# A change to a kernel

A Trainium2 kernel in Tile. Each change is traced through the code before it is run; then its result is given, and at the end why.

## The inputs

From the reference program:

~~~python
D_MODEL = 1024
BATCH = 1
SEQ = 256
DEPTH = 4
N_MIXERS = 3
HD = 64
H_MIX = 12
H_MEM = 4
MIX_W = H_MIX * HD
MEM_W = H_MEM * HD
N_MEM = 256
D_FF = 2816
ROPE_THETA = 10000.0
EPS = 1e-6
NEG = -1e30
FORCE = 1e9
RET_H = 6
RET_DK = 64
RET_DV = 128
RET_CHUNK = 128
DSA_H = 12
IDX_H = 8
IDX_D = 64
DSA_TOPK_MAX = 256
Q_BLK = 128
NSA_H = 12
NSA_G = 4
CMP_L = 32
CMP_S = 16
SLC_L = 64
SLC_N_MAX = 16
WIN = 512
SLC_Q_BLK = 16
N_A = (DEPTH + 2) // 3
N_B = (DEPTH + 1) // 3
N_C = DEPTH // 3
RET_SIZES = [RET_H * RET_DK, RET_H * RET_DK, RET_H * RET_DV, RET_H * RET_DV, MEM_W]
DSA_SIZES = [DSA_H * HD, HD, HD, IDX_H * IDX_D, IDX_D, IDX_H, MEM_W]
NSA_SIZES = [NSA_H * HD] + [NSA_G * HD] * 6 + [NSA_H * 3, MEM_W]
RET_COLS = sum(RET_SIZES)
DSA_COLS = sum(DSA_SIZES)
NSA_COLS = sum(NSA_SIZES)
kernel_name = 'hybrid_interleaved_retention_dsa_nsa_macaron'
_drawn_inputs = setup_inputs
def setup_inputs(seed: int = 0) -> dict:
    key = jax.random.key(seed)
    ks = jax.random.split(key, 24)
    f32 = jnp.float32
    def nrm(k, shape, fan_in):
        return jax.random.normal(k, shape, f32) * (fan_in ** -0.5)
    def gain(k, shape):
        return 1.0 + 0.05 * jax.random.normal(k, shape, f32)
    return {
        'x': jax.random.normal(ks[0], (BATCH, SEQ, D_MODEL), f32),
        'mem': jax.random.normal(ks[1], (BATCH, N_MEM, D_MODEL), f32),
        'ffn_norm': gain(ks[2], (DEPTH, 2, D_MODEL)),
        'ffn_w_gate': nrm(ks[3], (DEPTH, 2, D_MODEL, D_FF), D_MODEL),
        'ffn_w_up': nrm(ks[4], (DEPTH, 2, D_MODEL, D_FF), D_MODEL),
        'ffn_w_down': nrm(ks[5], (DEPTH, 2, D_FF, D_MODEL), D_FF),
        'mix_norm': gain(ks[6], (DEPTH, D_MODEL)),
        'w_out': nrm(ks[7], (DEPTH, MIX_W + MEM_W, D_MODEL), MIX_W + MEM_W),
        'mem_norm': gain(ks[8], (DEPTH, D_MODEL)),
        'mem_w_kv': nrm(ks[9], (DEPTH, D_MODEL, 2 * MEM_W), D_MODEL),
        'mem_qn': gain(ks[10], (DEPTH, HD)),
        'mem_kn': gain(ks[11], (DEPTH, HD)),
        'ret_w_in': nrm(ks[12], (N_A, D_MODEL, RET_COLS), D_MODEL),
        'dsa_w_in': nrm(ks[13], (N_B, D_MODEL, DSA_COLS), D_MODEL),
        'dsa_qn': gain(ks[14], (N_B, HD)),
        'dsa_kn': gain(ks[15], (N_B, HD)),
        'nsa_w_in': nrm(ks[16], (N_C, D_MODEL, NSA_COLS), D_MODEL),
        'nsa_qn': gain(ks[17], (N_C, HD)),
        'nsa_kn': gain(ks[18], (N_C, 3, HD)),
        'nsa_cmp_pos_k': 0.1 * jax.random.normal(ks[19], (N_C, CMP_L, HD), f32),
        'nsa_cmp_pos_v': 0.1 * jax.random.normal(ks[20], (N_C, CMP_L, HD), f32),
        'nsa_cmp_wk': nrm(ks[21], (N_C, CMP_L, HD, HD), CMP_L * HD),
        'nsa_cmp_wv': nrm(ks[22], (N_C, CMP_L, HD, HD), CMP_L * HD),
    }
def setup_inputs(seed=0):
    import zlib
    import numpy as np
    out = dict(_drawn_inputs(seed))
    spreads = {}
    factors = {'mem_norm': 4.438,
     'mem_qn': 5.937,
     'mem_kn': 6.04,
     'dsa_qn': 5.957,
     'dsa_kn': 6.41,
     'nsa_qn': 6.382,
     'nsa_kn': 6.835,
     'nsa_cmp_pos_k': 5.347}
    for name, (base, spread) in spreads.items():
        noise = np.random.default_rng([zlib.crc32(name.encode()), seed]).standard_normal(out[name].shape)
        drawn = base * np.exp(spread * noise) if base else spread * noise
        out[name] = __import__('jax').numpy.asarray(drawn.astype(out[name].dtype))
    for name, factor in factors.items():
        out[name] = (out[name] * factor).astype(out[name].dtype)
    return out
~~~

## The kernel

This version passes the check below. Parts that the changes do not touch are left out, as marked.

~~~python
from contextlib import ExitStack
import numpy as np
import concourse.bass as bass
import concourse.tile as tile
from concourse import mybir
F32 = mybir.dt.float32
F32R = mybir.dt.float32r
BF = mybir.dt.bfloat16
AF = mybir.ActivationFunctionType
OP = mybir.AluOpType
AX = mybir.AxisListType
PSUM = bass.MemoryType.PSUM
DEPTH = 4
NEG = -1.0e30
GONE = -3.0e38
EPS = 1e-6
FFN_ORDER = [("g", 0), ("g", 1), ("g", 2), ("g", 3), ("d", 0), ("g", 4), ("g", 5), ("d", 1),
             ("g", 6), ("g", 7), ("d", 2), ("g", 8), ("g", 9), ("d", 3), ("g", 10), ("d", 5), ("d", 4)]
C_CS, C_TRI, C_GI, C_DK, C_CM, C_ANY, C_CCS, C_BM = 0, 256, 384, 390, 396, 524, 525, 653
C_N = 657
B_ID, B_NEG, B_TRI, B_CMP = 0, 128, 256, 512
B_N = 542
def constants():
    f = np.zeros((128, C_N), np.float32)
    inv = np.float32(10000.0) ** (-np.arange(32, dtype=np.float32) / np.float32(32))
    def cs(pos):
        ang = (pos.astype(np.float32)[:, None] * inv[None, :]).astype(np.float64)
        c, s = np.cos(ang), np.sin(ang)
        return np.concatenate([c, c, -s, s], axis=1)
# ... lines 30 to 33 left out
    f[:60, C_BM:C_BM + 4] = np.tile(np.arange(4), 15)[:, None] == np.arange(4)
# ... lines 35 to 42 left out
    b[:, B_NEG:B_NEG + 128] = np.eye(128) * NEG
    b[:, B_TRI + 128:B_TRI + 256] = p[None, :] > p[:, None]
    for t in range(2):
        b[:, B_CMP + 15 * t:B_CMP + 15 * t + 15] = (31 + 16 * np.arange(15))[None, :] > (p + 128 * t)[:, None]
    return f, b.astype(mybir.dt.np(BF))
HALVES = 9
WAIT = {"rq": 2, "rk": 3, "mq": 1, "dq": 1, "ik": 3, "dk": 4, "iq": 1, "nk": 3, "h": 2, "mkv": 4, "m0": 2, "m1": 1,
        "z": 1, "ck": 3, "cv": 4, "cw": 1, "g": 1}
WARM = 9
A1, A2, A4 = 12, 13, 9
BANKS = {"A": ("A", 4), "B": ("B", 2), "C": ("C", 2)}
CHUNK_DECAY = [float(np.exp(128 * np.log(1.0 - 2.0 ** (-5.0 - h)))) for h in range(6)]
class Net:
    def __init__(self, ctx, tc, a, layers):
        self.tc, self.nc, self.a = tc, tc.nc, a
        self.layers = layers
        def pool(name, **k):
            return ctx.enter_context(tc.tile_pool(name=name, bufs=1, **k))
        self.cp, self.wp, self.ap, self.sp = pool("const"), pool("weights"), pool("act"), pool("small")
        self.ps = pool("psum", space=PSUM)
        self.units, self.raw, self.parts = [], {}, {}
        self.n_fetch = self.n_split = 0
        self.seq, self.due, self.queue, self.rate, self.memkv = [], [], [[], []], 1, {}
        self.st, self.splits = [{}, {}], []
        self.plan()
    def t4(self, shape, name, dt=F32):
        return self.ap.tile(shape, dt, name=name, tag="a4", bufs=A4)
    def t2(self, shape, name, dt=F32):
        return self.ap.tile(shape, dt, name=name, tag="a2", bufs=A2)
    def t1(self, shape, name, dt=F32):
        return self.ap.tile(shape, dt, name=name, tag="a1", bufs=A1)
    def ts(self, n, name):
        if n <= 16:
            return self.sp.tile([128, n], F32, name=name, tag="s16", bufs=40)
        return self.sp.tile([128, n], F32, name=name, tag="s60", bufs=5)
    def bank(self, name, kind):
        tag, bufs = BANKS[kind]
        return self.ps.tile([128, 512], F32, name=name, tag=tag, bufs=bufs)
    def pA(self, name):
        return [self.bank(f"{name}{b}", "A") for b in range(2)]
    def pB(self, name):
        return self.bank(name, "B")
    def pC(self, name):
        return self.bank(name, "C").rearrange("p (a b) -> p a b", a=4)
    def plan(self):
        a = self.a
        def ffn(i, j):
            for kind, u in FFN_ORDER:
                if kind == "g":
                    self.units.append(("w", [a["gu"][i, j, u, 0], a["gu"][i, j, u, 1]], None))
                elif u < 5:
                    self.units.append(("w", [a["dn"][i, j, 2 * u], a["dn"][i, j, 2 * u + 1]], None))
                else:
                    self.units.append(("w", [a["dn"][i, j, 10]], None))
        def memory(i):
            self.units.append(("w", [a["memT"]], None))
            self.units.append(("w", [a["mkv"][i, 0], a["mkv"][i, 1]], i))
            self.seq.append((len(self.units) - 2, 2))
        def both(n):
            self.seq += [(n, 0), (n, 1)]
        for j, i in enumerate(self.layers):
            n = len(self.units)
            ffn(i, 0)
            for u in range(n, len(self.units)):
                both(u)
            if j == 0:
                memory(i)
            kind = i % 3
            names = {0: ["ret"] * 5, 1: ["dsa0", "dsa1", "dsa2", "dsa2"],
                     2: ["nsa0", "nsa1", "nsa2", "nsa0", "nsa0", "nsa3"]}[kind]
            seen = {}
            for n in names:
                u = seen[n] = seen.get(n, -1) + 1
                w = a[n]
                idx = (i // 3, u) if n == "ret" else (u,)
                self.units.append(("w", [w[idx + (0,)], w[idx + (1,)]], None))
                both(len(self.units) - 1)
            if j + 1 < len(self.layers):
                memory(self.layers[j + 1])
            for u in range(2):
                self.units.append(("w", [a["wout"][i, u, 0], a["wout"][i, u, 1]], None))
            n = len(self.units)
            self.seq += [(n - 2, 0), (n - 1, 0), (n - 2, 1), (n - 1, 1)]
            ffn(i, 1)
            for u in range(n, len(self.units)):
                both(u)
    def fetch(self):
# ... lines 130 to 134 left out
        for ap in self.units[u][1]:
            n = ap.shape[1]
            r = self.wp.tile([128, n], F32, name="raw", tag="raw", bufs=3)
# ... lines 138 to 143 left out
    def split(self):
# ... lines 145 to 148 left out
        self.parts[u] = []
        gain = self.units[u][2]
        def quarter(b, r, q):
            n = r.shape[1]
            hi = self.wp.tile([128, n // 2], F32R, name="hi", tag="hi", bufs=HALVES)
            lo = self.wp.tile([128, n // 2], F32R, name="lo", tag="lo", bufs=HALVES)
# ... lines 155 to 169 left out
    def split_some(self, n, upto=-1):
        while self.splits and (n > 0 or self.splits[0][0] <= upto):
            self.splits.pop(0)[1]()
            n -= 1
    def advance(self):
        self.fetch()
        self.split()
    def mm3(self, out, ah, al, bh, bl, start, stop):
        mm = self.nc.tensor.matmul
        mm(out, ah, bh, start=start, stop=False)
        mm(out, ah, bl, start=False, stop=False)
        mm(out, al, bh, start=False, stop=stop)
    def project(self, out, s, u, order=range(8)):
        pr = self.parts[u]
        n = pr[0][0].shape[1] // 2
        order = list(order)
        for i, k in enumerate(order):
            wh, wl = pr[k // 2]
            c = slice(k % 2 * n, k % 2 * n + n)
            self.mm3(out[:, :n], s[0][:, k], s[1][:, k], wh[:, c], wl[:, c], i == 0, i == len(order) - 1)
            if i == 3:
                self.tick()
        return n
    def tick(self):
        due, self.due = self.due, []
        for n, fn in due:
            if n <= 1:
                fn()
            else:
                self.due.append((n - 1, fn))
        self.split_some(1 if len(self.splits) < 9 else 2)
        for q in self.queue:
            for _ in range(self.rate):
                if q:
                    q.pop(0)()
    def later(self, n, fn):
        self.due.append((n, fn))
    def flush(self, t):
        due, self.due = self.due, []
        for _, fn in due:
            fn()
        while self.queue[t]:
            self.queue[t].pop(0)()
    def rsqrt(self, ss, n, mul, add, name, rows=128):
        nc = self.nc
        m = self.ts(n, name + "_m")
        nc.gpsimd.tensor_scalar(m[:rows], ss, mul, add, op0=OP.mult, op1=OP.add)
        r = self.ts(n, name)
        nc.gpsimd.tensor_tensor(r[:rows], m[:rows], self.neghalf[:rows, :n], op=OP.pow)
        return r
    def norm_half(self, t, g, b, st):
        nc = self.nc
        if b == 0:
            st["s"] = (self.ap.tile([128, 8, 128], F32R, name=f"sh{t}", bufs=1),
                       self.ap.tile([128, 8, 128], F32R, name=f"sl{t}", bufs=1))
# ... lines 225 to 235 left out
    def norm_stats(self, t, st):
        nc = self.nc
        scr = self.t4([128, 1024], "scr")
        ss = self.ts(1, "ss")
        nc.scalar.activation(scr, self.X[t], AF.Square, accum_out=ss)
        r = self.rsqrt(ss, 1, 1.0 / 1024, EPS, "rstd")
        rh = self.ts(1, "rh")
        nc.gpsimd.tensor_scalar(rh, r, 0.5, None, op0=OP.mult)
        r2 = self.ts(1, "r2")
        nc.gpsimd.tensor_tensor(r2, r, r, op=OP.mult)
        st["n"] = (st["s"], r, rh, r2)
    def rope(self, dst, src, cs, heads, name, dup=0):
        nc = self.nc
        c, s = cs
        n = heads * 64
        a = (self.t2 if n > 256 else self.t1)([128, heads, 64], name + "_a")
        b = (self.t2 if n > 256 else self.t1)([128, heads, 64], name + "_b")
        shp = [128, heads, 64]
        v = src.rearrange("p (h d) -> p h d", d=64)
        bc = lambda x, w: x[:, None, :].to_broadcast([128, heads, w])
        nc.vector.tensor_mul(a, v, bc(c, 64))
        nc.vector.tensor_mul(b[:, :, :32], v[:, :, 32:], bc(s[:, :32], 32))
        nc.vector.tensor_mul(b[:, :, 32:], v[:, :, :32], bc(s[:, 32:], 32))
        return a, b
    def head_sq(self, src, heads, scale, name):
        nc = self.nc
        n = heads * 64
        sq = (self.t2 if n > 256 else self.t1)([128, heads, 64], name + "_sq")
        nc.scalar.activation(sq.rearrange("p h d -> p (h d)"), src, AF.Square, scale=scale)
        ss = self.ts(heads, name + "_ss")
        nc.vector.tensor_reduce(ss, sq, axis=AX.X, op=OP.add)
        return ss
    def turn(self, dst, srcs, eng, rows=128):
        nc = self.nc
        p = self.pC("pT")
        for k, s in enumerate(srcs):
            nc.tensor.transpose(p[:, k, :rows], s, self.ident[:rows, :rows])
        if eng == "act":
            nc.scalar.activation(dst, p[:, :len(srcs), :rows], AF.Copy)
        else:
            nc.vector.tensor_copy(dst, p[:, :len(srcs), :rows])
    def group(self, nk, heads, mask, scale, values, out, name):
        nc = self.nc
        nh = len(heads)
        m = nh // 2
        nch = nk // 128
        k = {}
        def weights():
            S = k["S"] = self.pA(name + "_s")
            Sv = [x[:, :m * nk].rearrange("p (m k) -> p m k", k=nk) for x in S]
            for b in range(2):
                if mask is not None:
                    n = mask.shape[1]
                    nc.tensor.matmul(Sv[b][:, :, nk - n:], self.cb[:, B_NEG:B_NEG + 128],
                                     mask[:, None, :].to_broadcast([128, m, n]), start=True, stop=True)
                for h in range(b, nh, 2):
                    nc.tensor.matmul(Sv[b][:, h // 2], heads[h][0](), heads[h][1], start=mask is None, stop=True,
                                     skip_group_check=mask is not None)
            mx = self.ts(nh, "mx")
            nb = self.ts(nh, "nb")
            swap = lambda x: x.rearrange("p (m b) -> p b m", b=2)
            P = k["P"] = self.t4([128, nh, nk], name + "_p")
            for b in range(2):
                nc.vector.tensor_reduce(swap(mx)[:, b], Sv[b], axis=AX.X, op=OP.max)
                nc.vector.scalar_tensor_tensor(swap(nb)[:, b], swap(mx)[:, b], -1.0, swap(scale)[:, b],
                                               op0=OP.mult, op1=OP.mult)
                for h in range(b, nh, 2):
                    nc.scalar.activation(P[:, h], Sv[b][:, h // 2], AF.Exp, bias=nb[:, h:h + 1],
                                         scale=scale[:, h:h + 1])
        def products():
            P = k["P"]
            items = [(h, c) for b in range(2) for h in range(b, nh, 2) for c in range(nch)]
            O = k["S"][0][:, :nh * 65].rearrange("p (h d) -> p h d", d=65)
            for g in range(0, len(items), 4):
                it = items[g:g + 4]
                PT = self.t2([128, 4, 128], name + "_pt")
                self.turn(PT[:, :len(it)], [P[:, h, c * 128:(c + 1) * 128] for h, c in it],
                          "act" if (g // 4) % 2 else "dve")
                for j, (h, c) in enumerate(it):
                    nc.tensor.matmul(O[:, h], PT[:, j], values(c, h), start=c == 0, stop=c == nch - 1)
            den = self.ts(nh, "den")
            nc.vector.reciprocal(den, O[:, :, 64])
            out(O, den)
        return weights, products
    def push_groups(self, t, groups):
        q = self.queue[t]
        for i, (w, p) in enumerate(groups):
            q.append(w)
            if i:
                q.append(groups[i - 1][1])
        q.append(groups[-1][1])
    def y_turn(self, t, ops, y, ks):
        nc = self.nc
        if not ops:
            ops["s"] = (self.ap.tile([128, 8, 128], F32R, name=f"sh{t}", bufs=1),
                        self.ap.tile([128, 8, 128], F32R, name=f"sl{t}", bufs=1))
        st = ops["s"]
        p = self.pC("pT")
        for i, k in enumerate(ks):
            nc.tensor.transpose(p[:, i], y[:, k * 128:(k + 1) * 128], self.ident)
        i = 0
        while i < len(ks):
            j = i + 1
            while j < len(ks) and ks[j] == ks[j - 1] + 1:
                j += 1
            d = slice(ks[i], ks[i] + j - i)
            nc.scalar.activation(st[0][:, d], p[:, i:j], AF.Copy)
            nc.vector.tensor_sub(st[1][:, d], p[:, i:j], st[0][:, d].bitcast(F32))
            i = j
    def mem_chain(self):
        for i in self.layers:
            um = yield
            self.mem_kv(i, um, um + 1)
    def mem_kv(self, i, um, uw):
        nc = self.nc
        mh, ml = zip(*self.parts[um])
        kT = self.t2([128, 2, 256], "mkT")
        V = self.t2([128, 2, 4, 65], "mV")
# ... lines 354 to 356 left out
            def __init__(self, tiles, c):
                self.t, self.c = [x.rearrange("p (k m) -> p k m", k=4) for x in tiles], c
            def __getitem__(self, key):
                return self.t[key[1] // 4][:, key[1] % 4, self.c]
        for m in range(2):
# ... lines 362 to 375 left out
            nc.gpsimd.tensor_tensor(k1, k0, rk[:, :, None].to_broadcast([128, 4, 64]), op=OP.mult)
            def turn(k1=k1, c=c):
                pt = self.pC("pT")
                for j in range(2):
                    nc.tensor.transpose(pt[:, j], k1[:, 2 * j:2 * j + 2].rearrange("p h d -> p (h d)"), self.ident)
                nc.scalar.activation(kT[:, :, c], pt[:, :2], AF.Copy, scale=self.mqk[:, i:i + 1])
            self.later(WAIT["mkv"], turn)
            self.tick()
    def mem_query(self, t, i, src, r, y):
        nc = self.nc
        q = self.t1([128, 256], "mq")
        nc.scalar.activation(q, src, AF.Copy, scale=r)
        ss = self.head_sq(src, 4, r, "mq")
        sc = self.rsqrt(ss, 4, 1.0, 64 * EPS, "msc")
        qT = self.t1([128, 2, 128], "mqT")
        self.later(WAIT["mq"], lambda: self.turn(qT, [q[:, :128], q[:, 128:]], "dve"))
        kT, V = self.memkv[i]
        e = lambda h: slice(h % 2 * 64, h % 2 * 64 + 64)
        heads = [(lambda h=h: qT[e(h), h // 2], kT[e(h), h // 2]) for h in range(4)]
        def out(O, den):
            nc.vector.tensor_mul(y[:, 768:].rearrange("p (h d) -> p h d", d=64), O[:, :, :64],
                                 den[:, :, None].to_broadcast([128, 4, 64]))
        return self.group(256, heads, None, sc, lambda c, h: V[:, c, h], out, "mem")
    def retention(self, t, ops, i, nrm):
        nc, L = self.nc, self.L
# ... lines 401 to 403 left out
        que = self.queue[t]
# ... lines 405 to 413 left out
        flat = lambda x: x.rearrange("p h d -> p (h d)")
# ... lines 415 to 423 left out
        qT = self.t2([128, 3, 128], "rqT")
# ... lines 425 to 428 left out
        mem = self.mem_query(t, i, p[:, 256:], r, y)
# ... lines 430 to 433 left out
        kT = self.t2([128, 3, 128], "rkT")
        self.later(WAIT["rk"], lambda: self.turn(kT, [flat(kd[:, 2 * j:2 * j + 2]) for j in range(3)], "act"))
        A = self.t4([128, 2, 3, 128], "rA")
        def inner():
            S = self.pA("rs")
            for b in range(2):
                for h in range(b, 6, 2):
                    e = slice(h % 2 * 64, h % 2 * 64 + 64)
                    nc.tensor.matmul(S[b][:, h // 2 * 128:h // 2 * 128 + 128], kT[e, h // 2], qT[e, h // 2],
                                     start=True, stop=True)
                nc.vector.tensor_mul(A[:, b], S[b][:, :384].rearrange("p (m k) -> p m k", k=128),
                                     cst[:, None, C_TRI:C_TRI + 128].to_broadcast([128, 3, 128]))
# ... lines 446 to 461 left out
        def outer():
            O = self.pA("ro")
# ... lines 464 to 467 left out
                    nc.tensor.matmul(Ov(h), qT[e, h // 2], L["state"][e, h // 2], start=True, stop=False)
# ... lines 469 to 500 left out
        nc.scalar.activation(th, p, AF.Tanh, scale=rh)
        nc.vector.scalar_tensor_tensor(sg[:, 256:], th, 1.0, p, op0=OP.add, op1=OP.mult)
        def last():
            nc.vector.tensor_mul(y[:, 256:768], onf[:, 256:], sg[:, 256:])
            self.y_turn(t, ops, y, [2, 3, 4, 5])
        que += [lambda: self.y_turn(t, ops, y, [6, 7, 0, 1]), last]
    def queries(self, t, p, r, cs, sc, z, qT):
        nc = self.nc
        ss = self.head_sq(p[:, :384], 6, r, "dq")
        rq = self.rsqrt(ss, 6, 1.0, 64 * EPS, "dq")
        nc.gpsimd.tensor_scalar(sc[:, 6 * z:6 * z + 6], rq, r, None, op0=OP.mult)
        q = self.t2([128, 6, 64], "dq")
        a, b = self.rope(None, p[:, :384], cs, 6, "dq")
        nc.vector.tensor_add(q, a, b)
        qt = self.t2([128, 3, 128], "dqT")
        qT.append(qt)
        flat = lambda x: x.rearrange("p h d -> p (h d)")
        self.later(WAIT["dq"], lambda: self.turn(qt, [flat(q[:, 2 * j:2 * j + 2]) for j in range(3)], "act"))
    def dsa(self, t, ops, i, nrm):
        nc, L = self.nc, self.L
        s, r, rh, r2 = nrm
        que = self.queue[t]
        nk = 128 * (t + 1)
        y = self.t4([128, 1024], f"y{t}")
        flat = lambda x: x.rearrange("p h d -> p (h d)")
# ... lines 526 to 539 left out
        ss = self.head_sq(p[:, 64:128], 1, r, "dk")
        rk = self.rsqrt(ss, 1, 1.0 / 64, EPS, "drk")
        rr = self.ts(1, "drr")
        nc.gpsimd.tensor_tensor(rr, rk, r, op=OP.mult)
# ... lines 544 to 547 left out
        nc.gpsimd.tensor_scalar(k, ab(k0), rr, None, op0=OP.mult)
# ... lines 549 to 551 left out
        mem = self.mem_query(t, i, p[:, 200:456], r, y)
# ... lines 553 to 569 left out
        def score(h0):
            S = self.pA("is")
# ... lines 572 to 582 left out
        def select():
            for _ in range(8):
                m8 = self.ts(8, "m8")
                nc.vector.max(m8, acc[:, :nk])
                nc.vector.match_replace(acc[:, :nk], in_to_replace=m8, in_values=acc[:, :nk], imm_value=GONE)
            nc.vector.scalar_tensor_tensor(unsel[:, :nk], acc[:, :nk], GONE,
                                           self.cb[:, B_TRI + 256 - nk:B_TRI + 256],
                                           op0=OP.not_equal, op1=OP.max)
        que += [lambda: score(0), lambda: score(4), select]
        mask = unsel[:, :nk]
        sc = self.ts(12, "dsc")
        qT = []
# ... lines 595 to 599 left out
        steps = [[0, 1, 2, 3], [4, 5, 6, 7], [8, 9, 10, 11]] if t else [list(range(6)), list(range(6, 12))]
        groups = []
        e = lambda h: slice(h % 2 * 64, h % 2 * 64 + 64)
        for hs in steps:
            heads = [(lambda h=h: qT[h // 6][e(h), h % 6 // 2], L["kT"][e(h), :nk]) for h in hs]
            def out(O, den, hs=hs):
                nc.vector.tensor_mul(
                    y[:, hs[0] * 64:hs[-1] * 64 + 64].rearrange("p (h d) -> p h d", d=64), O[:, :, :64],
                    den[:, :, None].to_broadcast([128, len(hs), 64]))
                self.y_turn(t, ops, y, list(range(hs[0] // 2, hs[-1] // 2 + 1)))
            groups.append(self.group(nk, heads, mask, sc[:, hs[0]:hs[-1] + 1], lambda c, h: L["v"][:, c], out, "dsa"))
        que.append(lambda: self.y_turn(t, ops, y, [6, 7]))
        self.push_groups(t, groups)
    def nsa(self, t, ops, i, nrm):
        nc, L = self.nc, self.L
        s, r, rh, r2 = nrm
        que = self.queue[t]
        nk = 128 * (t + 1)
        nb = 15 if t else 7
        nr = 4 * nb
        y = self.t4([128, 1024], f"y{t}")
        flat = lambda x: x.rearrange("p h d -> p (h d)")
        cst = self.cf
        sc = self.ts(12, "nsc")
        qT = []
        Q = lambda h: qT[h // 6][h % 2 * 64:h % 2 * 64 + 64, h % 6 // 2]
        u = yield
        if t == 0:
            L["z"] = [self.t4([128, 16, 15, 4], f"z{c}") for c in "kv"]
            L["cw"] = self.wp.tile([128, 2048], F32, name="raw", tag="raw", bufs=3)
            nc.sync.dma_start(L["cw"], self.a["cw"])
            L["ckT"] = self.ts(60, "ckT")
            L["bd"] = self.t1([128, 4, 64], "bd")
        ckT, bd = L["ckT"], L["bd"]
        cw = L["cw"].rearrange("p (c l e) -> p c l e", c=2, l=16)
        p = self.pB("p2")
        self.project(p, s, u)
        kc = self.t4([128, 2, 4, 2, 64], "kc")
        for c in range(2):
            nc.scalar.activation(kc[:, c], p[:, 256 * c:256 * c + 256].rearrange("p (g o d) -> p g o d", g=4, o=1)
                                 .to_broadcast([128, 4, 2, 64]), AF.Copy, scale=r)
        W = {}
        def blocks(c):
            pt = self.pC("pT")
            for g in range(4):
                nc.tensor.transpose(pt[:, g], kc[:, c, g].rearrange("p a d -> p (a d)"), self.ident)
            for l2 in range(2):
                e = slice(64 * l2, 64 * l2 + 64)
                for half in range(2):
                    m0 = 1 if (half and not t) else 0
                    m1 = 7 if (t and not half) else 8
                    n0 = m0 + 8 * t - half
                    n = m1 - m0
                    src = pt[e].rearrange("p g (m l o) -> p l m g o", l=8, o=2)[:, :, m0:m1, :, l2]
                    pos = self.cpos[c][e, 8 * half:8 * half + 8]
                    nc.vector.tensor_tensor(
                        L["z"][c][e, 8 * half:8 * half + 8, n0:n0 + n], src,
                        pos[:, :, None, None].to_broadcast([64, 8, n, 4]), op=OP.add)
        def conv(c, kv):
            pc = self.pC("pT").rearrange("p a b -> p (a b)")
            for lp in range(16):
                nc.tensor.matmul(pc[:60, :64], L["z"][c][:, lp].rearrange("p n g -> p (n g)"), cw[:, c, lp],
                                 start=lp == 0, stop=lp == 15)
            nc.scalar.activation(kv, pc[:60, :64], AF.Copy)
        def compress_k():
            cm = self.t2([128, 512], "cm")[:60]
            kv, sq, ka, kb, kk = cm[:, :64], cm[:, 128:192], cm[:, 192:256], cm[:, 256:320], cm[:, 320:448]
# ... lines 667 to 676 left out
            nc.vector.tensor_scalar(kk.rearrange("p (a d) -> p a d", a=2),
                                    ka[:, None, :].to_broadcast([60, 2, 64]), rc[:60], None, op0=OP.mult)
        def compress_v():
            vv = self.t1([128, 64], "cv")[:60]
            conv(1, vv)
            nc.vector.tensor_mul(bd[:60], vv[:, None, :].to_broadcast([60, 4, 64]),
                                 cst[:60, C_BM:C_BM + 4, None].to_broadcast([60, 4, 64]))
            self.turn(ckT[:, None, :60], [W["kk"]], "dve", rows=60)
        def cmp_weights():
            S = W["S"] = self.pA("cs")
            Sv = [x[:, :6 * nb].rearrange("p (m n) -> p m n", n=nb) for x in S]
            mx = self.ts(12, "cmx")
            mxv = mx.rearrange("p (m b) -> p b m", b=2)
            for b in range(2):
                nc.tensor.matmul(Sv[b], self.cb[:, B_NEG:B_NEG + 128],
                                 self.cb[:, None, B_CMP + 15 * t:B_CMP + 15 * t + nb].to_broadcast([128, 6, nb]),
                                 start=True, stop=True)
                for h in range(b, 12, 2):
                    e = slice(b * 64, b * 64 + 64)
                    nc.tensor.matmul(Sv[b][:, h // 2], Q(h),
                                     ckT[e, :nr].rearrange("p (n g) -> p g n", g=4)[:, h % 4],
                                     start=False, stop=True, skip_group_check=True)
                nc.vector.tensor_reduce(mxv[:, b], Sv[b], axis=AX.X, op=OP.max)
            D = self.t1([128, 3, nb, 4], "cd")
            for b in range(2):
                for g in range(2):
                    nc.vector.tensor_sub(D[:, :, :, 2 * g + b],
                                         Sv[b].rearrange("p (r g) n -> p g r n", g=2)[:, g],
                                         mx.rearrange("p (r g) -> p g r", g=4)[:, 2 * g + b, :, None]
                                         .to_broadcast([128, 3, nb]))
            nc.gpsimd.tensor_tensor(D, D, sc.rearrange("p (r o g) -> p r o g", r=3, o=1)
                                    .to_broadcast([128, 3, nb, 4]), op=OP.mult)
            P = W["P"] = self.t1([128, 3, nb, 4], "cp")
            nc.scalar.activation(P.rearrange("p r n g -> p (r n g)"), D.rearrange("p r n g -> p (r n g)"), AF.Exp)
            den = W["den"] = self.ts(12, "cden")
            nc.vector.tensor_reduce(den.rearrange("p (r g) -> p r g", g=4), P.rearrange("p r n g -> p r g n"),
                                    axis=AX.X, op=OP.add)
            nc.vector.reciprocal(den, den)
            nc.vector.tensor_mul(den, den, gt[:, :12])
        def cmp_products():
            P, S, den = W["P"], W["S"], W["den"]
            PT = self.t2([128, 3, 128], "cpt")
            pp = self.pC("pT")
            for j in range(3):
                nc.tensor.transpose(pp[:nr, j], P[:, j].rearrange("p n g -> p (n g)"), self.ident)
            nc.scalar.activation(PT[:nr], pp[:nr, :3], AF.Copy)
            for j in range(3):
                nc.tensor.matmul(S[j // 2][:, j % 2 * 256:j % 2 * 256 + 256], PT[:nr, j], flat(bd)[:nr],
                                 start=True, stop=True)
            for b, (h0, n) in enumerate(((0, 8), (8, 4))):
                nc.vector.tensor_mul(y[:, h0 * 64:(h0 + n) * 64].rearrange("p (h d) -> p h d", d=64),
                                     S[b][:, :n * 64].rearrange("p (h d) -> p h d", d=64),
                                     den[:, h0:h0 + n, None].to_broadcast([128, n, 64]))
        self.later(WAIT["z"], lambda: blocks(0))
        self.later(WAIT["z"] + 1, lambda: blocks(1))
        if t:
            self.later(WAIT["ck"], compress_k)
            self.later(WAIT["cv"], compress_v)
        for z in range(2):
            u = yield
            p = self.pB("p1")
            self.project(p, s, u)
            if not z:
                gt = self.ts(36, "gt")
                nc.scalar.activation(gt, p[:, 384:420], AF.Tanh, scale=rh)
                nc.gpsimd.tensor_scalar(gt, gt, 0.5, 0.5, op0=OP.mult, op1=OP.add)
                if not t:
                    nc.gpsimd.tensor_scalar(gt[:, :12], gt[:, :12], cst[:, C_ANY:C_ANY + 1], None, op0=OP.mult)
            self.queries(t, p, r, L["qcs"][t], sc, z, qT)
        que += [lambda: None] * WAIT["cw"] + [cmp_weights, lambda: None, cmp_products]
        u = yield
        if t == 0:
            L["kT"] = self.t4([128, 4, 256], "nkT")
            L["v"] = [self.t2([128, 2, 4, 65], f"nv{c}") for c in "sw"]
            for v in L["v"]:
                nc.gpsimd.memset(v[:, :, :, 64:65], 1.0)
        p = self.pB("p3")
        self.project(p, s, u)
        ss = self.head_sq(p, 8, r, "nk")
        rk = self.rsqrt(ss, 8, 1.0 / 64, EPS, "nrk")
        rr = self.ts(8, "nrr")
        nc.gpsimd.tensor_scalar(rr, rk, r, None, op0=OP.mult)
        k = self.t2([128, 8, 64], "nk")
        for b_ in range(2):
            a, b = self.rope(None, p[:, 256 * b_:256 * b_ + 256], L["kcs"][b_][t], 4, "nk")
            nc.vector.tensor_add(k[:, 4 * b_:4 * b_ + 4], a, b)
        kn = self.t2([128, 8, 64], "nkn")
        nc.gpsimd.tensor_tensor(kn, k, rr[:, :, None].to_broadcast([128, 8, 64]), op=OP.mult)
        self.later(WAIT["nk"], lambda: self.turn(L["kT"][:, :, t * 128:t * 128 + 128],
                                        [flat(kn[:, 2 * j:2 * j + 2]) for j in range(4)], "act"))
        u = yield
        p = self.pB("p4")
        self.project(p, s, u)
        for b_ in range(2):
            nc.scalar.activation(L["v"][b_][:, t, :, :64],
                                 p[:, 256 * b_:256 * b_ + 256].rearrange("p (g d) -> p g d", d=64), AF.Copy, scale=r)
        steps = [[0, 1, 2, 3], [4, 5, 6, 7], [8, 9, 10, 11]] if t else [list(range(6)), list(range(6, 12))]
        mask = self.cb[:, B_TRI + 128:B_TRI + 256]
        groups = []
        done = [False]
        waiting = []
        def turned(ks):
            if done[0]:
                self.y_turn(t, ops, y, ks)
            else:
                waiting.append(ks)
        for hs in steps:
            for b_ in range(2):
                heads = [(lambda h=h: Q(h), L["kT"][h % 2 * 64:h % 2 * 64 + 64, 2 * b_ + h % 4 // 2, :nk]) for h in hs]
                def out(O, den, hs=hs, b_=b_):
                    n = len(hs)
                    w = self.ts(n, "gw")
                    nc.vector.tensor_mul(w, den, gt[:, 12 * (1 + b_) + hs[0]:12 * (1 + b_) + hs[-1] + 1])
                    tmp = self.t2([128, n, 64], "otmp")
                    nc.vector.tensor_mul(tmp, O[:, :, :64], w[:, :, None].to_broadcast([128, n, 64]))
                    yv = y[:, hs[0] * 64:hs[-1] * 64 + 64]
                    nc.gpsimd.tensor_tensor(yv, yv, flat(tmp), op=OP.add)
                    if b_:
                        turned(list(range(hs[0] // 2, hs[-1] // 2 + 1)))
                groups.append(self.group(nk, heads, mask, sc[:, hs[0]:hs[-1] + 1],
                                         lambda c, h, hs=hs, b_=b_: L["v"][b_][:, c, hs[h] % 4], out, "nsa"))
        que += [lambda: None] * WAIT["g"]
        self.push_groups(t, groups)
        u = yield
        p = self.pB("p0")
        self.project(p, s, u)
        done[0] = True
        mem = self.mem_query(t, i, p[:, :256], r, y)
        def rest():
            for ks in waiting:
                self.y_turn(t, ops, y, ks)
        que[2:2] = [mem[0], rest, mem[1]]
        que.append(lambda: self.y_turn(t, ops, y, [6, 7]))
    def cs(self, t):
        c = self.cf[:, C_CS + 128 * t:C_CS + 128 * (t + 1)]
        return c[:, :64], c[:, 64:]
    def layer_consts(self, i):
        nc = self.nc
        kind = i % 3
        self.L = {}
        if kind == 0:
            return
        n = 2 if kind == 1 else 4
        ga = self.t4([128, n, 2, 64], "ga")
        nc.gpsimd.dma_start(ga.rearrange("p a b d -> p (a b d)"), self.a["dgain" if kind == 1 else "ngain"])
        m = 3 if kind == 2 else 2
        tab = self.ap.tile([128, 3, 2, 2, 64], F32, name="tab", bufs=1)
        def table(dst, g, base, rows):
            b = base.rearrange("p (c d) -> p c d", c=2)
            nc.gpsimd.tensor_tensor(dst, b, ga[:rows, g], op=OP.mult)
# ... lines 827 to 842 left out
    def ffn(self, t, g, st):
        nc = self.nc
        H, acc, nd = {}, None, 0
        X = self.X[t]
        for kind, ui in FFN_ORDER:
# ... lines 848 to 850 left out
            if kind == "g":
# ... lines 852 to 858 left out
                hl = H[ui] = self.t2([128, 2, 2, 128], "hT", F32R)
                def turn(h=h, hl=hl):
                    c = self.pC("pT")
                    for k in range(2):
                        nc.tensor.transpose(c[:, k], h[:, k * 128:k * 128 + 128], self.ident)
                    nc.scalar.activation(hl[:, 0], c[:, :2], AF.Copy)
                    nc.vector.tensor_sub(hl[:, 1], c[:, :2], hl[:, 0].bitcast(F32))
# ... lines 866 to 890 left out
    def chain(self, t):
        nc = self.nc
        X = self.X[t]
# ... lines 894 to 918 left out
    def run(self):
        nc, a = self.nc, self.a
        cp = self.cp
        self.X = [cp.tile([128, 1024], F32, name=f"x{t}") for t in range(2)]
        self.cf = cp.tile([128, C_N], F32, name="cf")
        self.cb = cp.tile([128, B_N], BF, name="cb")
        self.ident = cp.tile([128, 128], F32, name="ident")
        self.gains = cp.tile([128, 16, 8], F32, name="gains")
        self.neghalf = cp.tile([128, 12], F32, name="neghalf")
# ... lines 928 to 930 left out
        warm = cp.tile([128, 512], BF, name="warm")
# ... lines 932 to 950 left out
        mq = cp.tile([128, 2, 4], F32, name="mqk")
        nc.gpsimd.dma_start(mq.rearrange("p a b -> p (a b)"), a["mqk"])
        late = []
        def memory():
            self.mqk = cp.tile([128, 4], F32, name="mqkp")
            nc.gpsimd.tensor_tensor(self.mqk, mq[:, 0], mq[:, 1], op=OP.mult)
            self.rmem = []
            for m in range(2):
                x = self.t4([128, 1024], "memx")
                nc.gpsimd.dma_start(x, a["mem"][m * 128:(m + 1) * 128])
                ss = self.ts(1, "memss")
                nc.scalar.activation(x, x, AF.Square, accum_out=ss)
                mm = self.ts(1, "memm")
                nc.gpsimd.tensor_scalar(mm, ss, 1.0 / 1024, EPS, op0=OP.mult, op1=OP.add)
                r = cp.tile([128, 1], F32, name=f"rmem{m}")
                nc.gpsimd.tensor_tensor(r, mm, self.neghalf[:, :1], op=OP.pow)
                self.rmem.append(r)
        seen = -1
        for n, (u, t) in enumerate(self.seq):
# ... lines 970 to 979 left out
            if n == 10:
                memory()
def units_of(w, cols):
    lead = w.shape[:-2]
    n = w.shape[-1] // cols
    z = w.reshape(lead + (2, 4, 128, n, cols))
    m = len(lead)
    z = z.transpose(tuple(range(m)) + (m + 3, m, m + 2, m + 1, m + 4))
    return z.reshape(lead + (n, 2, 128, 4 * cols))
# ... lines 989 to 992 left out
    mem = g("mem").reshape(256, 1024)
# ... lines 994 to 1002 left out
    qn, kn = g("mem_qn"), g("mem_kn")
# ... lines 1004 to 1007 left out
    cols = np.concatenate([np.arange(0, 512), np.arange(512, 768), np.arange(2304, 2560), np.arange(768, 2304)])
# ... lines 1009 to 1015 left out
    q, kc, vc, ks, vs, kw, vw, ga, qm = np.split(w, np.cumsum([768] + [256] * 6 + [36])[:8], axis=1)
# ... lines 1017 to 1031 left out
    def gain_rows(rows):
        r = np.concatenate([np.concatenate([x, x[32:], x[:32]]) for x in rows])
        return np.broadcast_to(r[None], (128, r.shape[0]))
    out["dgain"] = gain_rows([g("dsa_qn")[0], g("dsa_kn")[0]])
    nk = g("nsa_kn")[0]
    out["ngain"] = gain_rows([g("nsa_qn")[0], nk[1], nk[2], nk[0]])
    cw = np.stack([g("nsa_cmp_wk")[0], g("nsa_cmp_wv")[0]])
# ... lines 1039 to 1044 left out
def build(nc, arrays, layers=range(DEPTH)):
    a = {n: nc.dram_tensor(n, v.shape, mybir.dt.from_np(v.dtype), kind="ExternalInput").ap()
         for n, v in arrays.items()}
    a["out"] = nc.dram_tensor("out", (256, 1024), F32, kind="ExternalOutput").ap()
    with tile.TileContext(nc) as tc:
        with ExitStack() as ctx:
            Net(ctx, tc, a, list(layers)).run()
def kernel(**inputs):
    import concourse.bacc as bacc
    from concourse.bass_utils import run_bass_kernel_spmd
    arrays = layout(inputs)
    nc = bacc.Bacc("TRN2", target_bir_lowering=False, num_devices=1)
    build(nc, arrays)
    r = run_bass_kernel_spmd(nc, [arrays], core_ids=[0])
    return r.results[0]["out"].reshape(1, 256, 1024)
~~~

## The check

Each version is built for the chip and then run in the instruction-level simulator with its race detector on. The run must end, and the outputs must be finite and agree with the reference within bounds. A version can fail by a data race, a semaphore race, a deadlock, NaN or inf, wrong values, a read of memory that it has not written, or a refusal by the build. The simulator fills memory that was never written with NaN and refuses most reads of bytes that still belong to an earlier tile. Tile gives a tile its slot at its first write; tiles of one tag take their slots in the order in which the code first writes them, while other ready work may be reordered; a deadlock over slots is found when the kernel is built. The race detector takes semaphore waits and drains, with what follows from them, as order. Queue order serves between TensorE's matmuls and transposes, except in the row-tile case below; on another engine it does not order a compute instruction's write after an earlier compute instruction's read, whatever the distance. It also counts as data races, when nothing orders them, two engines on one PSUM bank and 32-partition quadrant, reads included; two matmuls from different row tiles of one tiling mode into one bank and quadrant; and two Pool instructions in which different Q7 cores both read or both write the same 16 partitions, the cores being counted from each operand's start partition. A wait on an engine's compute instruction covers its earlier compute instructions. Most reads of SBUF or PSUM bytes last written under another tensor's name are refused, padding included.

## Change 1, to the kernel above

~~~diff
--- before.py
+++ after.py
@@ -47,7 +47,8 @@
     return f, b.astype(mybir.dt.np(BF))
 HALVES = 9
 WAIT = {"rq": 2, "rk": 3, "mq": 1, "dq": 1, "ik": 3, "dk": 4, "iq": 1, "nk": 3, "h": 2, "mkv": 4, "m0": 2, "m1": 1,
-        "z": 1, "ck": 3, "cv": 4, "cw": 1, "g": 1}
+        "z": 1, "ck": 3, "cv": 4, "g": 2}
+CMPAT, MEMAT = (0, 0), (1, 2)
 WARM = 9
 A1, A2, A4 = 12, 13, 9
 BANKS = {"A": ("A", 4), "B": ("B", 2), "C": ("C", 2)}
@@ -109,7 +110,7 @@
                 memory(i)
             kind = i % 3
             names = {0: ["ret"] * 5, 1: ["dsa0", "dsa1", "dsa2", "dsa2"],
-                     2: ["nsa0", "nsa1", "nsa2", "nsa0", "nsa0", "nsa3"]}[kind]
+                     2: ["nsa0", "nsa0", "nsa0", "nsa1", "nsa2", "nsa3"]}[kind]
             seen = {}
             for n in names:
                 u = seen[n] = seen.get(n, -1) + 1
@@ -620,17 +621,11 @@
         y = self.t4([128, 1024], f"y{t}")
         flat = lambda x: x.rearrange("p h d -> p (h d)")
         cst = self.cf
-        sc = self.ts(12, "nsc")
-        qT = []
-        Q = lambda h: qT[h // 6][h % 2 * 64:h % 2 * 64 + 64, h % 6 // 2]
         u = yield
         if t == 0:
             L["z"] = [self.t4([128, 16, 15, 4], f"z{c}") for c in "kv"]
             L["cw"] = self.wp.tile([128, 2048], F32, name="raw", tag="raw", bufs=3)
             nc.sync.dma_start(L["cw"], self.a["cw"])
-            L["ckT"] = self.ts(60, "ckT")
-            L["bd"] = self.t1([128, 4, 64], "bd")
-        ckT, bd = L["ckT"], L["bd"]
         cw = L["cw"].rearrange("p (c l e) -> p c l e", c=2, l=16)
         p = self.pB("p2")
         self.project(p, s, u)
@@ -638,6 +633,10 @@
         for c in range(2):
             nc.scalar.activation(kc[:, c], p[:, 256 * c:256 * c + 256].rearrange("p (g o d) -> p g o d", g=4, o=1)
                                  .to_broadcast([128, 4, 2, 64]), AF.Copy, scale=r)
+        if t == 0:
+            L["ckT"] = self.ts(60, "ckT")
+            L["bd"] = self.t1([128, 4, 64], "bd")
+        ckT, bd = L["ckT"], L["bd"]
         W = {}
         def blocks(c):
             pt = self.pC("pT")
@@ -682,6 +681,99 @@
             nc.vector.tensor_mul(bd[:60], vv[:, None, :].to_broadcast([60, 4, 64]),
                                  cst[:60, C_BM:C_BM + 4, None].to_broadcast([60, 4, 64]))
             self.turn(ckT[:, None, :60], [W["kk"]], "dve", rows=60)
+        self.later(WAIT["z"], lambda: blocks(0))
+        self.later(WAIT["z"] + 1, lambda: blocks(1))
+        if t:
+            self.later(WAIT["ck"], compress_k)
+            self.later(WAIT["cv"], compress_v)
+        u = yield
+        if t == 0:
+            L["kT"] = self.t4([128, 4, 256], "nkT")
+            L["v"] = [self.t2([128, 2, 4, 65], f"nv{c}") for c in "sw"]
+            for v in L["v"]:
+                nc.gpsimd.memset(v[:, :, :, 64:65], 1.0)
+        p = self.pB("p3")
+        self.project(p, s, u)
+        ss = self.head_sq(p, 8, r, "nk")
+        rk = self.rsqrt(ss, 8, 1.0 / 64, EPS, "nrk")
+        rr = self.ts(8, "nrr")
+        nc.gpsimd.tensor_scalar(rr, rk, r, None, op0=OP.mult)
+        k = self.t2([128, 8, 64], "nk")
+        for b_ in range(2):
+            a, b = self.rope(None, p[:, 256 * b_:256 * b_ + 256], L["kcs"][b_][t], 4, "nk")
+            nc.vector.tensor_add(k[:, 4 * b_:4 * b_ + 4], a, b)
+        kn = self.t2([128, 8, 64], "nkn")
+        nc.gpsimd.tensor_tensor(kn, k, rr[:, :, None].to_broadcast([128, 8, 64]), op=OP.mult)
+        self.later(WAIT["nk"], lambda: self.turn(L["kT"][:, :, t * 128:t * 128 + 128],
+                                        [flat(kn[:, 2 * j:2 * j + 2]) for j in range(4)], "act"))
+        u = yield
+        p = self.pB("p4")
+        self.project(p, s, u)
+        for b_ in range(2):
+            nc.scalar.activation(L["v"][b_][:, t, :, :64],
+                                 p[:, 256 * b_:256 * b_ + 256].rearrange("p (g d) -> p g d", d=64), AF.Copy, scale=r)
+        sc = self.ts(12, "nsc")
+        qT = []
+        Q = lambda h: qT[h // 6][h % 2 * 64:h % 2 * 64 + 64, h % 6 // 2]
+        mask = self.cb[:, B_TRI + 128:B_TRI + 256]
+        state = {"done": False, "turns": [], "seen": set()}
+        def turned(ks):
+            if state["done"]:
+                self.y_turn(t, ops, y, ks)
+            else:
+                state["turns"] += ks
+        def add(O, w, h0, n):
+            yv = y[:, h0 * 64:(h0 + n) * 64]
+            y3 = yv.rearrange("p (h d) -> p h d", d=64)
+            wb = w[:, :, None].to_broadcast([128, n, 64])
+            hs = set(range(h0, h0 + n))
+            old = hs <= state["seen"]
+            assert old or not hs & state["seen"]
+            state["seen"] |= hs
+            if not old:
+                nc.vector.tensor_mul(y3, O, wb)
+            else:
+                tmp = (self.t2 if n > 4 else self.t1)([128, n, 64], "otmp")
+                nc.vector.tensor_mul(tmp, O, wb)
+                nc.gpsimd.tensor_tensor(yv, yv, flat(tmp), op=OP.add)
+        def attention(parts, full):
+            heads, cols = [], []
+            for b_, h0, n in parts:
+                for h in range(h0, h0 + n):
+                    heads.append((lambda h=h: Q(h), L["kT"][h % 2 * 64:h % 2 * 64 + 64, 2 * b_ + h % 4 // 2, :nk]))
+                    cols.append((b_, h % 4))
+            if len(parts) == 1:
+                scl = sc[:, parts[0][1]:parts[0][1] + parts[0][2]]
+            else:
+                scl = self.ts(len(heads), "nsc2")
+                n = 0
+                for b_, h0, m in parts:
+                    nc.gpsimd.tensor_copy(scl[:, n:n + m], sc[:, h0:h0 + m])
+                    n += m
+            def out(O, den):
+                w = self.ts(len(heads), "gw")
+                n = 0
+                for b_, h0, m in parts:
+                    g0 = 12 * (1 + b_) + h0
+                    nc.vector.tensor_mul(w[:, n:n + m], den[:, n:n + m], gt[:, g0:g0 + m])
+                    add(O[:, n:n + m, :64], w[:, n:n + m], h0, m)
+                    n += m
+                if full:
+                    turned(full)
+            return self.group(nk, heads, mask, scl, lambda c, h: L["v"][cols[h][0]][:, c, cols[h][1]], out, "nsa")
+        def cmp_products():
+            P, S, den = W["P"], W["S"], W["den"]
+            PT = self.t2([128, 3, 128], "cpt")
+            pp = self.pC("pT")
+            for j in range(3):
+                nc.tensor.transpose(pp[:nr, j], P[:, j].rearrange("p n g -> p (n g)"), self.ident)
+            nc.scalar.activation(PT[:nr], pp[:nr, :3], AF.Copy)
+            for j in range(3):
+                nc.tensor.matmul(S[j // 2][:, j % 2 * 256:j % 2 * 256 + 256], PT[:nr, j], flat(bd)[:nr],
+                                 start=True, stop=True)
+            for h0, n in ((0, 6), (6, 2), (8, 4)):
+                O = S[h0 // 8][:, h0 % 8 * 64:(h0 % 8 + n) * 64].rearrange("p (h d) -> p h d", d=64)
+                add(O, den[:, h0:h0 + n], h0, n)
         def cmp_weights():
             S = W["S"] = self.pA("cs")
             Sv = [x[:, :6 * nb].rearrange("p (m n) -> p m n", n=nb) for x in S]
@@ -713,25 +805,6 @@
                                     axis=AX.X, op=OP.add)
             nc.vector.reciprocal(den, den)
             nc.vector.tensor_mul(den, den, gt[:, :12])
-        def cmp_products():
-            P, S, den = W["P"], W["S"], W["den"]
-            PT = self.t2([128, 3, 128], "cpt")
-            pp = self.pC("pT")
-            for j in range(3):
-                nc.tensor.transpose(pp[:nr, j], P[:, j].rearrange("p n g -> p (n g)"), self.ident)
-            nc.scalar.activation(PT[:nr], pp[:nr, :3], AF.Copy)
-            for j in range(3):
-                nc.tensor.matmul(S[j // 2][:, j % 2 * 256:j % 2 * 256 + 256], PT[:nr, j], flat(bd)[:nr],
-                                 start=True, stop=True)
-            for b, (h0, n) in enumerate(((0, 8), (8, 4))):
-                nc.vector.tensor_mul(y[:, h0 * 64:(h0 + n) * 64].rearrange("p (h d) -> p h d", d=64),
-                                     S[b][:, :n * 64].rearrange("p (h d) -> p h d", d=64),
-                                     den[:, h0:h0 + n, None].to_broadcast([128, n, 64]))
-        self.later(WAIT["z"], lambda: blocks(0))
-        self.later(WAIT["z"] + 1, lambda: blocks(1))
-        if t:
-            self.later(WAIT["ck"], compress_k)
-            self.later(WAIT["cv"], compress_v)
         for z in range(2):
             u = yield
             p = self.pB("p1")
@@ -743,70 +816,27 @@
                 if not t:
                     nc.gpsimd.tensor_scalar(gt[:, :12], gt[:, :12], cst[:, C_ANY:C_ANY + 1], None, op0=OP.mult)
             self.queries(t, p, r, L["qcs"][t], sc, z, qT)
-        que += [lambda: None] * WAIT["cw"] + [cmp_weights, lambda: None, cmp_products]
-        u = yield
-        if t == 0:
-            L["kT"] = self.t4([128, 4, 256], "nkT")
-            L["v"] = [self.t2([128, 2, 4, 65], f"nv{c}") for c in "sw"]
-            for v in L["v"]:
-                nc.gpsimd.memset(v[:, :, :, 64:65], 1.0)
-        p = self.pB("p3")
-        self.project(p, s, u)
-        ss = self.head_sq(p, 8, r, "nk")
-        rk = self.rsqrt(ss, 8, 1.0 / 64, EPS, "nrk")
-        rr = self.ts(8, "nrr")
-        nc.gpsimd.tensor_scalar(rr, rk, r, None, op0=OP.mult)
-        k = self.t2([128, 8, 64], "nk")
-        for b_ in range(2):
-            a, b = self.rope(None, p[:, 256 * b_:256 * b_ + 256], L["kcs"][b_][t], 4, "nk")
-            nc.vector.tensor_add(k[:, 4 * b_:4 * b_ + 4], a, b)
-        kn = self.t2([128, 8, 64], "nkn")
-        nc.gpsimd.tensor_tensor(kn, k, rr[:, :, None].to_broadcast([128, 8, 64]), op=OP.mult)
-        self.later(WAIT["nk"], lambda: self.turn(L["kT"][:, :, t * 128:t * 128 + 128],
-                                        [flat(kn[:, 2 * j:2 * j + 2]) for j in range(4)], "act"))
-        u = yield
-        p = self.pB("p4")
-        self.project(p, s, u)
-        for b_ in range(2):
-            nc.scalar.activation(L["v"][b_][:, t, :, :64],
-                                 p[:, 256 * b_:256 * b_ + 256].rearrange("p (g d) -> p g d", d=64), AF.Copy, scale=r)
-        steps = [[0, 1, 2, 3], [4, 5, 6, 7], [8, 9, 10, 11]] if t else [list(range(6)), list(range(6, 12))]
-        mask = self.cb[:, B_TRI + 128:B_TRI + 256]
-        groups = []
-        done = [False]
-        waiting = []
-        def turned(ks):
-            if done[0]:
-                self.y_turn(t, ops, y, ks)
+            h = 6 * z
+            que += [lambda: None] * WAIT["g"]
+            if t:
+                gs = [attention([(0, h, 4)], None), attention([(1, h, 4)], None),
+                      attention([(0, h + 4, 2), (1, h + 4, 2)], [3, 4, 5] if z else None)]
             else:
-                waiting.append(ks)
-        for hs in steps:
-            for b_ in range(2):
-                heads = [(lambda h=h: Q(h), L["kT"][h % 2 * 64:h % 2 * 64 + 64, 2 * b_ + h % 4 // 2, :nk]) for h in hs]
-                def out(O, den, hs=hs, b_=b_):
-                    n = len(hs)
-                    w = self.ts(n, "gw")
-                    nc.vector.tensor_mul(w, den, gt[:, 12 * (1 + b_) + hs[0]:12 * (1 + b_) + hs[-1] + 1])
-                    tmp = self.t2([128, n, 64], "otmp")
-                    nc.vector.tensor_mul(tmp, O[:, :, :64], w[:, :, None].to_broadcast([128, n, 64]))
-                    yv = y[:, hs[0] * 64:hs[-1] * 64 + 64]
-                    nc.gpsimd.tensor_tensor(yv, yv, flat(tmp), op=OP.add)
-                    if b_:
-                        turned(list(range(hs[0] // 2, hs[-1] // 2 + 1)))
-                groups.append(self.group(nk, heads, mask, sc[:, hs[0]:hs[-1] + 1],
-                                         lambda c, h, hs=hs, b_=b_: L["v"][b_][:, c, hs[h] % 4], out, "nsa"))
-        que += [lambda: None] * WAIT["g"]
-        self.push_groups(t, groups)
+                gs = [attention([(0, h, 6)], None), attention([(1, h, 6)], [3, 4, 5] if z else None)]
+            if z:
+                gs.insert(CMPAT[t], (cmp_weights, cmp_products))
+            self.push_groups(t, gs)
         u = yield
         p = self.pB("p0")
         self.project(p, s, u)
-        done[0] = True
+        state["done"] = True
         mem = self.mem_query(t, i, p[:, :256], r, y)
-        def rest():
-            for ks in waiting:
-                self.y_turn(t, ops, y, ks)
-        que[2:2] = [mem[0], rest, mem[1]]
-        que.append(lambda: self.y_turn(t, ops, y, [6, 7]))
+        k = min(MEMAT[t], len(que))
+        que[k:k] = mem
+        que.append(lambda: self.y_turn(t, ops, y, [6, 7, 0, 1]))
+        que.append(lambda: self.y_turn(t, ops, y, [2]))
+        if state["turns"]:
+            que.append(lambda: self.y_turn(t, ops, y, state["turns"]))
     def cs(self, t):
         c = self.cf[:, C_CS + 128 * t:C_CS + 128 * (t + 1)]
         return c[:, :64], c[:, 64:]
~~~

### Trace

1. The hunks in order.
 - `WAIT`: drops `cw`, sets `g` to 2; adds `CMPAT = (0, 0)`, `MEMAT = (1, 2)`.
 - `plan`: layer-2 units become nsa0, nsa0, nsa0, nsa1, nsa2, nsa3.
 - `nsa` head: `sc`, `qT`, `Q` move down; `ckT` (tag s60) and `bd` (a1) are made after `kc`.
 - The key (`p3`) and value (`p4`) projections move before the queries.
 - New `add`, `attention` (s16 `nsc2`, `gw`; a1/a2 `otmp`), and `cmp_products` through `add`.
 - Groups are pushed per `z`, with the compression group inserted into the second list.
 - Tail: `mem` goes in at `MEMAT[t]`; three `y_turn` entries are appended.

2. Do the weights still match their projections? `seen` counts nsa0 as 0, 1, 2 in both orders. New yields are p2, p3, p4, p1, p1, p0, which take nsa0/0, nsa0/1, nsa0/2, nsa1, nsa2, nsa3. Each projection keeps its old unit, so `u = seen[n] = seen.get(n, -1) + 1` closes this.

3. Is `ckT` complete before t=0's compression reads it? After p2 of t=1, `later(3, compress_k)` and `later(4, compress_v)` have run by the ticks of p4 t0 and p4 t1, with at least one tick per project. `cmp_weights` enters a queue only after z=1. `compress_v` writes `bd` and turns into `ckT` before that. `compress_k` is partly left out; its call order is printed.

4. Are `kT` and `v` present? t=1's `kT` turn, `later(3)` after p3 t1, has run by z0 t0's tick. t=1's first group cannot be popped before z1 t0's tick. t=0 reads `:nk` = 128 columns, written by p4 t1's tick. `v` is written right after p4, and its ones column by the memset. `qT[0]` is turned one tick after `queries`, and due work precedes the queues in `tick`. Closed.

5. Can `assert old or not hs & state["seen"]` fire? For t=1, z=0: heads {0..3} new, {0..3} old, then {4,5} new and {4,5} old. Compression: {0..5} old, {6,7} new, {8..11} new. Then z=1 finds all old. For t=0: {0..5} new, old, compression old/new/new, {6..11} old, old. All z=0 products precede `cmp_products` in the queue. No firing, and every y column is assigned before it is added to.

6. Are operands legal? `add` reads one PSUM tensor on the Vector engine. Its Pool add uses only SBUF `yv` and `tmp`, as the Trainium skill's PSUM page requires, since GpSimd has no PSUM access. Slices of S: `S[0][0:384]`, `S[0][384:512]`, `S[1][0:256]` match the three matmul outputs. In the mixed group heads [h+4, h+5, h+4, h+5] keep even/odd parity, so each bank `Sv[b]` sees one row tile of K. `scl` is copied by Pool from columns `queries` wrote in the same `z`. Closed.

7. `y_turn` coverage: [3,4,5] from `full`, [6,7,0,1], [2]: all eight, at most four per bank. With `full` firing before `done`, the list is kept in `turns` and replayed. The new `sh` tile (bufs=1) is first written only after p0 is projected. Closed.

8. PSUM tag A: `("A", 4)`; each group takes two in `pA` and holds them until `out`, so two groups fit. Does the queue ever need three? The printed rate is 1 (`self.queue, self.rate = ... 1`); `chain`, which may change it or flush, is partly left out. Number ticks z0t1=T1, z1t0=T2, z1t1=T3, p0t0=T4, p0t1=T5.
 - t=0 after z0: [d, d, w0, w1, p0, p1]. Counting only the tick inside `project`: T1 d, T2 d, T3 w0, T4 w1.
 - t=1 after z0 (T1): [d, d, w0, w1, p0, w2, p1, p2]. On that count T2 d, T3 d, T4 w0, T5 w1.
 On that count, at T4, t0 w0, t0 w1 and t1 w0 are all emitted before any product.

9. The memory insertions, on that count. t=0 after p0: the queue [p0, p1, d, d, cw, ...] with k=1 becomes [p0, m0, m1, p1, ...]. t=1 after p0: [p0, w2, p1, p2, ...] with k=2 becomes [p0, w2, m0, m1, p1, ...]. For t=1 alone, w1 and w2 are open when m0 is emitted, which asks for six of four banks. m0's banks then need p1 (or p2) to finish.

10. Can p1 go ahead of m1? p1's `turn` takes a `pT` of tag C. m1's `turn` writes its `pT` earlier in the code, and tiles of one tag are first written in code order. m1's transposes read P of the memory group, which is written from S of m0, whose slot waits on w1's release in p1's `out`. So m0 waits for p1, p1's `pT` waits for m1's `pT`, and m1 waits for m0: a closed cycle. The s16 tag repeats it, with m0's `mx` and `nb` coming before p1's `den`.

11. Is the same shape in the old queue? There, on the same tick count, after p0, t=0 held [w1, p0, w2, ...] and the insertion at 2 gave [w1, p0, mem0, rest, mem1, w2, ...]. w0 is closed by p0 before mem0 opens, so one queue holds two groups at most. The old t=1 groups were appended only after p4 t1 and still spent a dummy first. The two queues overlapped only if t=0 was not flushed by then; where the flush sits is left out. The new code starts t1 w0 earlier than before.

12. How far does this rest on unseen lines? At rate 2, t=1 would have popped down to [d, d, cw, ...] and k=2 would place m0, m1 safely. t=0 would have [cw, m0, m1, Aw]. The only printed assignment is 1; `chain` and `run` are partly left out, so the cycle is likely rather than certain.

13. Other tags: a4 holds nkT, two y and up to a few P tiles against nine, since kc and z are dead once compression has run. The a1 `otmp` tiles are short-lived. No failure was found here.

14. Weighing: values, indices, units and first writes come out consistent in steps 2 to 7. The outstanding fault is the memory group opened as a third holder of the A banks, with its product ahead of the product that would free them. With the printed rate it closes a slot cycle that the build would find. The forecast is a deadlock, held with reserve because the rate and the flush are not fully visible.

Verdict before the run: it deadlocks (chance of passing: 43 in 100).

### Result

The version passed the check.

## Why change 1 passed

A near version read memory that it had not written, or went out of bounds:

~~~text
RuntimeError: Attempt to read data for sbuf tensor y1_10119 (id: 1790) accessed memory that's potentially conflicting with
  - kc_10217 (line 70, 
~~~

From that version to this one:

~~~diff
--- before.py
+++ after.py
@@ -49,5 +49,5 @@
 WAIT = {"rq": 2, "rk": 3, "mq": 1, "dq": 1, "ik": 3, "dk": 4, "iq": 1, "nk": 3, "h": 2, "mkv": 4, "m0": 2, "m1": 1,
         "z": 1, "ck": 3, "cv": 4, "g": 2}
-CMPAT, MEMAT = (1, 1), (1, 2)
+CMPAT, MEMAT = (0, 0), (1, 2)
 WARM = 9
 A1, A2, A4 = 12, 13, 9
@@ -727,6 +727,9 @@
             y3 = yv.rearrange("p (h d) -> p h d", d=64)
             wb = w[:, :, None].to_broadcast([128, n, 64])
-            if h0 not in state["seen"]:
-                state["seen"].add(h0)
+            hs = set(range(h0, h0 + n))
+            old = hs <= state["seen"]
+            assert old or not hs & state["seen"]
+            state["seen"] |= hs
+            if not old:
                 nc.vector.tensor_mul(y3, O, wb)
             else:
@@ -769,10 +772,7 @@
                 nc.tensor.matmul(S[j // 2][:, j % 2 * 256:j % 2 * 256 + 256], PT[:nr, j], flat(bd)[:nr],
                                  start=True, stop=True)
-            for b, (h0, n) in enumerate(((0, 8), (8, 4))):
-                tmp = self.t2([128, n, 64], "ctmp")
-                nc.vector.tensor_mul(tmp, S[b][:, :n * 64].rearrange("p (h d) -> p h d", d=64),
-                                     den[:, h0:h0 + n, None].to_broadcast([128, n, 64]))
-                yv = y[:, h0 * 64:(h0 + n) * 64]
-                nc.gpsimd.tensor_tensor(yv, yv, flat(tmp), op=OP.add)
+            for h0, n in ((0, 6), (6, 2), (8, 4)):
+                O = S[h0 // 8][:, h0 % 8 * 64:(h0 % 8 + n) * 64].rearrange("p (h d) -> p h d", d=64)
+                add(O, den[:, h0:h0 + n], h0, n)
         def cmp_weights():
             S = W["S"] = self.pA("cs")
~~~

The easiest place to break is the first write of `y`. Its a4 slot may hold an earlier tile's bytes, so each column must be assigned before the Pool add reads it.

In the near version `CMPAT` was (1, 1). For t=1 the compression products then ran after the z=0 groups and only `attention([(0, h, 4)], None)` with h=6, so heads 0 to 9 were written. Its `(8, 4)` step added into columns 512 to 767 of `yv`, but heads 10 and 11 (columns 640 to 767) had no writer yet. The message names `y1`, the `y` of t=1, as read where bytes of `kc` may remain; both are a4 tiles, and heads 10 and 11 are the only columns of `y1` that the near version reads before a write. For t=0 the first group of six had covered heads 6 to 11.

Now `for h0, n in ((0, 6), (6, 2), (8, 4))` goes through `add`. With `old = hs <= state["seen"]`, compression finds 0 to 5 old and assigns 6, 7 and 8 to 11. All later groups are old. The set matters: a test on `h0` alone would find 10 unseen at t=1 and overwrite compression's heads 10 and 11 (not run).

The deciding rule, that bytes of an earlier tile may not be read, comes from the check and the message.

On a chip. No chip run of this version is shown, and a pass in the simulator leaves that open.

The trace in hindsight. Step 8 went wrong: "each group takes two in `pA` and holds them until `out`". `products` uses only `O = k["S"][0]`; the last reader of an ordinary group's `S[1]` is the Exp in `weights`. An open attention or memory group therefore keeps one A bank, not two.

In step 9, w1 and w2 keep two banks and m0 asks for two: four of four, not "six of four". Step 10's cycle needs m0 to wait for p1, so it falls with that count. The s16 repeat needs the same wait of m0 for p1, so it falls too. Only compression keeps both banks, since `S[j // 2]` receives its products.

Step 14 ranked this unproved cycle above step 5, which had correctly closed the real risk by walking the head sets. The pass shows that no slot cycle exists; the exact queue interleaving is not pinned by the printed lines.

To carry over. When queued groups share a PSUM tag, count each bank to its own last reader instead of holding a whole group's banks to its end. When accumulation order changes, check that every column's first contribution assigns, tracking whole head ranges where partitions differ.
